# A change to a kernel

A Trainium2 kernel in raw Bass. Each change is traced through the code before it is run; then its result is given, and at the end why.

## The inputs

From the reference program:

~~~python
D_MODEL = 1024
BATCH = 1
SEQ = 512
DEPTH = 2
CHUNK = 64
Q_BLOCK = 128
EPS = 1e-6
N_A = (DEPTH + 1) // 2
N_B = DEPTH - N_A
D_FF = 2816
S5_GROUP = 16
S5_GROUPS = D_MODEL // S5_GROUP
S5_STATE = 64
S5_DT_MIN = 1e-3
S5_DT_MAX = 1e-1
MLA_HEADS = 8
NOPE_DIM = 128
ROPE_DIM = 64
V_DIM = 128
Q_LORA = 256
KV_LORA = 128
ROPE_BASE = 10000.0
kernel_name = "yoco_s5_mla_macaron_trunk"
~~~

The reference program's inputs, by name, type and shape:

~~~text
x: float32 [1, 512, 1024]
positions: int32 [1, 512]
norm_gains: float32 [2, 3, 1024]
ffn_w_in: float32 [2, 2, 1024, 5632]
ffn_w_out: float32 [2, 2, 2816, 1024]
s5_lambda_re: float32 [1, 64, 64]
s5_lambda_im: float32 [1, 64, 64]
s5_log_step: float32 [1, 64]
s5_b_re: float32 [1, 64, 64, 16]
s5_b_im: float32 [1, 64, 64, 16]
s5_c_re: float32 [1, 64, 16, 64]
s5_c_im: float32 [1, 64, 16, 64]
s5_d: float32 [1, 1024]
s5_w_glu: float32 [1, 1024, 2048]
kv_in_norm: float32 [1024]
w_dkv: float32 [1024, 192]
kv_latent_norm: float32 [128]
w_ukv: float32 [128, 2048]
mla_w_dq: float32 [1, 1024, 256]
mla_q_norm: float32 [1, 256]
mla_w_uq: float32 [1, 256, 1536]
mla_w_o: float32 [1, 1024, 1024]
final_norm: float32 [1024]
~~~

## The kernel

This version passes the check below. Parts that the changes do not touch are left out, as marked.

~~~python
import numpy as np
import concourse.bass as bass
from concourse import mybir
F32 = mybir.dt.float32
F32R = mybir.dt.float32r
I32 = mybir.dt.int32
ALU = mybir.AluOpType
ACT = mybir.ActivationFunctionType
AX = mybir.AxisListType
P = 128
SEQ = 512
D = 1024
DT = D // P
FF = 2816
FT = FF // P
HEADS = 8
QK_SCALE = float(1.0 / np.sqrt(192.0))
EPS = 1e-6
NEG = -3.0e38
GROUPS, GC, ST = 64, 16, 64
T = 8
STEPS = SEQ // T
GB = 8
BLOCKS = GROUPS // GB
M = T + 1
RING = 4
AHEAD = 3
FFN_PACKS = 3 * FT
HALF = FT // 2
FFN0A1 = 0
FFN0A2 = FFN0A1 + 3 * HALF
GLU = FFN0A2 + 3 * HALF
FFN0B = GLU + 2 * DT
KVD = FFN0B + FFN_PACKS
FFN1A = KVD + 2
DQ = FFN1A + FFN_PACKS
UKV = DQ + 2
UQ = UKV + 2
WO = UQ + 4
FFN1B = WO + DT
N_PACKS = FFN1B + FFN_PACKS
N_LOADS = N_PACKS
TILES = {FFN0A1: HALF, FFN0A2: HALF, FFN0B: FT, FFN1A: FT, FFN1B: FT}
F_BASE = {FFN0A1: 0, FFN0A2: HALF, FFN0B: FT, FFN1A: 2 * FT, FFN1B: 3 * FT}
X_BASE = {s: DT * i for i, s in enumerate((FFN0A1, FFN0A2, GLU, FFN0B, FFN1A, WO, FFN1B))}
H_BASE = {FFN0A1: 0, FFN0B: DT, KVD: 2 * DT, FFN1A: 3 * DT, DQ: 4 * DT, FFN1B: 5 * DT}
IN, OUT = range(2)
S5_STAGES = (FFN0A1, FFN0A2)
TURN_AT = {(FFN0A1, IN, 4): 0, (FFN0A1, IN, 7): 1, (FFN0A1, IN, 9): 2, (FFN0A1, OUT, 2): 3, (FFN0A1, OUT, 5): 4,
# ... lines 50 to 57 stand in the diff
ADDED = {n: ADD_OF[n] + {N_S5: DT - 3, N_FINAL: DT - 2}.get(n, DT - 1) for n in SUMS}
HALVES = (slice(0, SEQ // 2), slice(SEQ // 2, SEQ))
G_IN0A, G_S5, G_IN0B, G_KV, G_IN1A, G_DQ, G_IN1B, G_FIN = (8 * i for i in range(8))
C_LAT, C_QN, C_SGN, C_SGNR, C_INVF = 64, 65, 67, 68, 69
C_T8 = 70
N_COLS = C_T8 + T
O_B, O_COS, O_SIN, O_C, O_T = 0, 1024, 1536, 2048, 3072
OPS = 4096
def build(nc, xT, wstream, cols, consts, mask, pos, lam, bcd, dskip, out):
    ops_dram = nc.dram_tensor("s5_ops", [BLOCKS, P, OPS], F32, kind="Internal").ap()
    u_dram = nc.dram_tensor("s5_u", [DT, T, GC, GB, STEPS], F32, kind="Internal").ap()
    y_dram = nc.dram_tensor("s5_y", [DT, T, GC, GB, STEPS], F32, kind="Internal").ap()
    base = (nc.sbuf_base + 31) // 32 * 32
    def at(name, shape, dt, offset):
        return nc.alloc_sbuf_tensor_at(name, shape, dt, offset=base + offset)
    K = 1024
    o_x, o_h, o_g, o_w, o_raw, o_s = 0, 16 * K, 48 * K, 136 * K, 168 * K, 184 * K
    X = at("x_res", [P, DT, SEQ], F32, o_x)
    H = at("h_split", [P, DT, 2, SEQ], F32R, o_h)
    G = at("g_split", [P, FT, 2, SEQ], F32R, o_g)
    W = at("w_split", [P, RING, 2, 1024], F32R, o_w)
    RAW = at("w_raw", [P, RING, 1024], F32, o_raw)
    RSTD = at("rstd", [P, SEQ], F32, o_s)
    GT = at("gate", [P, SEQ], F32, o_s + 2 * K)
    UT = at("up", [P, SEQ], F32, o_s + 4 * K)
    ACC = at("sq_sum", [P, SEQ], F32, o_s + 6 * K)
    SQ = at("sq", [P, 2, SEQ], F32, o_s + 8 * K)
    CN = at("c_kv", [P, SEQ], F32, o_s + 12 * K)
    KR = at("k_rope", [P, SEQ], F32, o_s + 14 * K)
    COS = at("rope_cos", [P, SEQ], F32, o_s + 16 * K)
    SIN = at("rope_sin", [P, SEQ], F32, o_s + 18 * K)
    DIAG = at("rstd_diagonal", [P, 4, P], F32, o_s + 12 * K)
    o_c = o_s + 20 * K
    COLS = at("cols", [P, N_COLS], F32, o_c + 1312)
    SQ0 = at("first_sq", [P, DT, SEQ], F32, o_g)
    RT = at("rstd_by_step", [P, STEPS], F32, o_c + 1312 + 4 * N_COLS + 8)
    ONES = at("ones", [P, P], F32, o_c + 288)
    EYE = at("eye", [P, P], F32, o_c + 800)
    STAT = at("attn_stat", [P, 32], F32, o_c + 2080)
    R8 = at("r8", [P, GROUPS], F32, o_c + 2208)
    assert base + o_c + 2208 + 4 * GROUPS <= nc.sbuf_top
    t_at = [o_g + HALF * 4 * K]
    def tmp(name, shape, dt=F32):
        t = at(name, shape, dt, t_at[0])
        t_at[0] += (int(np.prod(shape[1:])) * 4 + 31) // 32 * 32
        assert t_at[0] <= o_w
        return t
    LAM = tmp("lam", [P, 3, GROUPS])
    PW = tmp("lam_pow", [P, 2, M, GROUPS])
    PWS = tmp("lam_pow_signed", [P, 2, M, GROUPS])
    PA = tmp("u64_pow", [P, 2, 8, GROUPS])
    PB = tmp("u8_pow", [P, 2, 8, GROUPS])
    EC = tmp("e_coef", [P, 2, GROUPS])
    BC = [tmp("bc_in_even", [P, 4, GB * GC]), at("bc_in_odd", [P, 4, GB * GC], F32, o_s + 16 * K)]
    CP = tmp("c_pow", [P, GB, M, GC])
    BP = tmp("b_pow", [P, GB, T, GC])
    OUTB = tmp("ops_out", [P, 2048])
    DS = tmp("d_skip", [GC, GROUPS])
    DI = tmp("d_eye", [GC, GB, GC])
    TM = tmp("s5_tmp", [P, GB * M * GC])
    KT = at("k_window", [GC, GB, 15, GC], F32, o_s + 6 * K)
    S6 = at("s5_small", [P, 24, GROUPS], F32, o_g + HALF * 4 * K - 24 * GROUPS * 4)
    POS = at("pos", [P, SEQ], I32, o_s + 14 * K)
    N_RING = 4
    HN = at("x_gained", [P, N_RING, T, STEPS], F32, o_s + 12 * K)
    UY = at("u_and_y", [P, GROUPS, STEPS], F32, o_h + 16 * K)
    SLOT = [at(f"op_slot{i}", [P, OPS], F32, o) for i, o in enumerate(
        (o_h, o_g + 48 * K, o_g + 64 * K, o_g, o_g + 16 * K, o_g + 32 * K))]
    N_SLOTS = len(SLOT)
    o_5 = o_g + 80 * K
    XS = at("state", [P, 2, GB, STEPS + 1], F32, o_5)
    ZS = [at("state_turned0", [P, SEQ], F32, o_5 + 2 * 2080), at("state_turned1", [P, SEQ], F32, o_s + 6 * K)]
    IC = [at(f"input_cos{i}", [P, SEQ], F32, o_s + o) for i, o in enumerate((2 * K, 16 * K))]
    ZC = [at(f"state_cos{i}", [P, SEQ], F32, o_s + o) for i, o in enumerate((12 * K, 18 * K))]
    YT = at("y_tokens", [P, DT, SEQ], F32, o_g + 64 * K)
    RR = at("r_of_steps", [P, GB, STEPS], F32, o_s)
    KN = at("k_nope", [P, HEADS, SEQ], F32, o_g)
    VV = at("v", [P, 4, HEADS * P], F32, o_g + 16 * K)
    QN = at("q_nope", [P, HEADS, SEQ], F32, o_g + 32 * K)
    QR = at("q_rope_and_rows", [P, HEADS, SEQ], F32, o_g + 48 * K)
# ... lines 138 to 166 left out
    s_g_hi, s_g_lo = sem("g_hi"), sem("g_lo")
# ... lines 168 to 198 left out
    FFNS = [FFN0A1, FFN0A2, FFN0B, FFN1A, FFN1B]
    BASE = {FFN0A1: 0, FFN0A2: 0, FFN0B: 4, FFN1A: 0, FFN1B: 0}
# ... lines 201 to 258 left out
    def turn_banks(place):
        return BASE[FFN0A1] + (4 if place == IN else 0)
# ... lines 261 to 292 left out
    with nc.Block() as block:
        @block.sync
        def _(sp):
# ... lines 296 to 324 left out
            def store_behind(stage, place, i):
                return stage + (2 * i + 3 if place == IN else 2 * TILES[stage] + out_end(stage, i)[0] + 1) + AHEAD + RING
            stores = {store_behind(*at): k for at, k in TAPS_AT.items()}
            table_stores = {store_behind(*at): k for at, k in TABLES_AT.items()}
            u_loads = {store_behind(FFN0A2, OUT, k + 2): k for k in range(3)}
# ... lines 330 to 347 left out
            sp.wait_ge(s_used, FFN0A2 + 3 * HALF)
# ... lines 349 to 379 left out
        def _(pool):
# ... lines 381 to 385 left out
            tt, ts = nc.gpsimd.tensor_tensor, nc.gpsimd.tensor_scalar
            def sum_squares(n, tiles=DT):
                for k in range(1, tiles):
                    pool.wait_ge(s_sq, SQ_OF[n] + k + 1)
                    if ADD_OF[n] + k > 1:
                        pool.wait_ge(s_sum, ADD_OF[n] + k - 1)
                    nc.gpsimd.tensor_tensor(ACC[:], ACC[:], SQ[:, k % 2, :], ALU.add).then_inc(s_sum, 1)
            def make_powers(k):
                first = k == 0
                def chan(ap):
                    return ap.rearrange("p (g c) -> p g c", g=GB)
                def power(tab, ri, n):
                    return (tab[:, ri, 0:n, block_groups(k)].rearrange("p m g -> p g m").unsqueeze(3)
                            .broadcast_to([P, GB, n, GC]))
                def spread(ap, n):
                    return chan(ap).unsqueeze(2).broadcast_to([P, GB, n, GC])
                tmc = TM[:].rearrange("p (g m c) -> p g m c", g=GB, m=M)
                tmb = TM[:, 0:GB * T * GC].rearrange("p (g m c) -> p g m c", g=GB, m=T)
                if k + 1 < BLOCKS:
                    pool.dma_start(BC[(k + 1) % 2][:], bcd[k + 1]).then_inc(s_bc[(k + 1) % 2], 16)
                bc = BC[k % 2]
                pool.wait_ge(s_bc[k % 2], 16 * (k // 2 + 1))
                tt(tmc, spread(bc[:, 3, :], M), power(PWS, 1, M), ALU.mult)
                if not first:
                    pool.wait_ge(s_turned, k)
                    pool.wait_ge(s_cpst, k * 16)
                tt(CP[:], spread(bc[:, 2, :], M), power(PWS, 0, M), ALU.mult).then_inc(s_cp, 1)
                pool.wait_ge(s_cp, k * 3 + 1)
                tt(CP[:], CP[:], tmc, ALU.subtract).then_inc(s_cp, 1)
                pool.wait_ge(s_cp, k * 3 + 2)
                tt(BP[:], spread(bc[:, 0, :], T), power(PW, 0, T), ALU.mult)
                tt(tmb, spread(bc[:, 1, :], T), power(PW, 1, T), ALU.mult).then_inc(s_cp, 1)
                pool.wait_ge(s_cp, k * 3 + 3)
                tt(BP[:], BP[:], tmb, ALU.subtract).then_inc(s_made, 1)
                pool.wait_ge(s_made, k + 1)
                pool.dma_start(ops_dram[k][:, O_C:O_T].rearrange("p (g n) -> p g n", g=GB),
                               CP[:, :, 1:M, :].rearrange("p g m c -> p g (m c)")).then_inc(s_cpst, 16)
            nc.gpsimd.memset(RSTD[:], 0.0).then_inc(s_warm, 1)
            pool.dma_start(ONES[:], consts[0]).then_inc(s_const, 16)
            pool.dma_start(EYE[:], consts[1]).then_inc(s_const, 16)
            pool.dma_start(DS[:], dskip).then_inc(s_const, 16)
            pool.dma_start(BC[0][:], bcd[0]).then_inc(s_bc[0], 16)
            for q, v in ((0, 1.0), (1, 0.0)):
                nc.gpsimd.memset(PW[:, q, 0, :], v)
                for tab in (PA, PB):
                    nc.gpsimd.memset(tab[:, q, 0, :], v)
            pool.wait_ge(s_args, 1)
            reduced(ts, tt, link, S6[:, 1, :], S6[:, 8, :], S6[:, 3, :]).then_inc(s_args, 1)
            pool.wait_ge(s_trig, 2)
            pool.wait_ge(s_expo, 2)
            link(ts(S6[:, 4, :], S6[:, 4, :], col(C_SGN), None, ALU.mult))
            tt(PW[:, 0, 1, :], S6[:, 7, :], S6[:, 5, :], ALU.mult)
            link(tt(PW[:, 1, 1, :], S6[:, 7, :], S6[:, 4, :], ALU.mult))
            pool.wait_ge(s_small, 1)
            lr, li, nr, ni = LAM[:, 0, :], S6[:, 13, :], S6[:, 14, :], PW[:, 1, 1, :]
            link(ts(nr, PW[:, 0, 1, :], -1.0, None, ALU.add))
            tt(S6[:, 17, :], nr, lr, ALU.mult)
            tt(S6[:, 18, :], ni, li, ALU.mult)
            tt(S6[:, 19, :], ni, lr, ALU.mult)
            link(tt(S6[:, 20, :], nr, li, ALU.mult))
            tt(S6[:, 17, :], S6[:, 17, :], S6[:, 18, :], ALU.add)
            link(tt(S6[:, 19, :], S6[:, 19, :], S6[:, 20, :], ALU.subtract))
            tt(EC[:, 0, :], S6[:, 17, :], S6[:, 15, :], ALU.mult)
            link(tt(EC[:, 1, :], S6[:, 19, :], S6[:, 15, :], ALU.mult))
            t1, t2 = TM[:, 0:256], TM[:, 256:512]
            powers(tt, link, PW, T, t1, t2)
            link(tt(PWS[:].rearrange("p a m g -> p (a m g)"), PW[:].rearrange("p a m g -> p (a m g)"),
                    col(C_SGN).broadcast_to([P, 2 * M * GROUPS]), ALU.mult))
            ec = [EC[:, ri, :].unsqueeze(1).broadcast_to([P, T, GROUPS]) for ri in range(2)]
            e1, e2 = (TM[:, 512 * q:512 * (q + 1)].rearrange("p (m g) -> p m g", m=T) for q in range(2))
            cmul(tt, link, PW[:, 0, 0:T, :], PW[:, 1, 0:T, :], PW[:, 0, 0:T, :], PW[:, 1, 0:T, :], ec[0], ec[1], e1, e2)
            make_powers(0)
            u1, u2, u4 = (S6[:, 5, :], S6[:, 4, :]), (S6[:, 9, :], S6[:, 10, :]), (S6[:, 11, :], S6[:, 12, :])
            squared(tt, link, u2, u1, t1, t2)
            squared(tt, link, u4, u2, t1, t2)
            squared(tt, link, (PB[:, 0, 1, :], PB[:, 1, 1, :]), u4, t1, t2)
            make_powers(1)
            powers(tt, link, PB, 7, t1, t2)
            make_powers(2)
            squared(tt, link, (PA[:, 0, 1, :], PA[:, 1, 1, :]), (PB[:, 0, 4, :], PB[:, 1, 4, :]), t1, t2)
# ... lines 466 to 471 stand in the diff
            pool.wait_ge(s_tabst, 16 * BLOCKS)
            pool.wait_ge(s_cpst, 16 * BLOCKS)
            for k in (1, 2):
                pool.dma_start(op_slot(k), ops_dram[k]).then_inc(s_slot[k], 16)
            pool.wait_ge(s_used, FFN0A2 + 2 * HALF)
            pool.dma_start(op_slot(0), ops_dram[0]).then_inc(s_slot[0], 16)
            sum_squares(N_S5, DT - 2)
            def scale_u(k):
                pool.wait_ge(s_uld[k], 16)
                uk = UY[:, k * GB:(k + 1) * GB, :]
                tt(uk, uk, RT[:].unsqueeze(1).broadcast_to([P, GB, STEPS]), ALU.mult).then_inc(s_un, 1)
            def cos(dst, src, k):
                cosb = op_slot(k)[:, O_COS:O_COS + 512]
                return tt(dst[k % 2][:], src, cosb, ALU.mult)
            def input_cos(k):
                pool.wait_ge(s_sc, k + 1)
                if k == 1:
                    pool.wait_ge(s_ust[6], 16)
                if k >= 2:
                    pool.wait_ge(s_z, k - 1)
                cos(IC, SQ[:, k % 2, :], k).then_inc(s_ic, 1)
            def state_cos(k):
                pool.wait_ge(s_z, k + 1)
                if k < 2:
                    pool.wait_ge(s_ust[4 + 3 * k], 16)
                if k >= 2:
                    pool.wait_ge(s_xs, k - 1)
                cos(ZC, ZS[k % 2][:], k).then_inc(s_zc, 1)
            pool.wait_ge(s_rstd, N_S5 + 1)
            scale_u(1)
            scale_u(2)
            input_cos(0)
            scale_u(3)
            input_cos(1)
            for k in range(BLOCKS):
                state_cos(k)
                if k + 2 < BLOCKS:
                    input_cos(k + 2)
                if k + 4 < BLOCKS:
                    scale_u(k + 4)
            pool.wait_ge(s_xs, BLOCKS)
            pool.dma_start(POS[:], pos).then_inc(s_pos, 16)
            sum_squares(N_IN0B)
            pool.wait_ge(s_pos, 16)
            link(nc.gpsimd.tensor_copy(SIN[:], POS[:]))
            link(ts(SIN[:], SIN[:], col(C_INVF), None, ALU.mult))
            reduced(ts, tt, link, SIN[:], CN[:], COS[:]).then_inc(s_ang, 1)
            pool.wait_ge(s_trig, 4)
            ts(SIN[:], SIN[:], col(C_SGNR), None, ALU.mult).then_inc(s_rope, 1)
            sum_squares(N_KV)
            sum_squares(N_DQ)
            pool.wait_ge(s_used, FFN1A + 3 * FT)
            for par in range(2):
                side = slice(64 * (1 - par), 64 * (1 - par) + 64)
                pool.dma_start(QR[side, par:HEADS:2, :], mask[0].unsqueeze(1).broadcast_to([64, HEADS // 2, SEQ])
                               ).then_inc(s_rows, 16)
            pool.wait_ge(s_cs_lo, 1)
            pool.wait_ge(s_sum, ADDED[N_DQ])
            nc.gpsimd.tensor_copy(CN[64:P, :], KR[64:P, :]).then_inc(s_kro, 1)
            pool.wait_ge(s_kro, 1)
            for par in range(2):
                side = slice(64 * (1 - par), 64 * (1 - par) + 64)
                pool.dma_start(KRP[par][side, :], mask[1]).then_inc(s_rows, 16)
            sum_squares(N_IN1B)
            sum_squares(N_FINAL, DT - 1)
        @block.scalar
        def _(act):
            def split(stage, j, i=None):
                c = stage + j + AHEAD
                if i is None and c >= N_PACKS:
                    return
                r = c % RING
                turn = c // RING + 1
                if i is None:
                    act.wait_ge(s_raw[r], 16 * turn)
                    if c >= RING:
                        act.wait_ge(s_used, c - RING + 1)
                else:
                    act.wait_ge(s_raw[r], i * 16 + 16 * turn)
                    act.wait_ge(s_used, i * 4 + (c - RING + 1))
# ... lines 552 to 565 left out
            def s5_input(k):
                act.wait_ge(s_x, X_BASE[FFN0A2] + k + 1)
# ... lines 568 to 594 left out
            def s5_ops(stage, place, i):
                if (stage, place, i) in TAPS_AT:
                    copy_ops(TAPS_AT[stage, place, i], place)
# ... lines 598 to 602 left out
            def ffn_in_loop(stage):
# ... lines 604 to 607 left out
                for f in range(1, TILES[stage] - 1):
# ... lines 609 to 611 left out
                    s5_ops(stage, IN, f)
# ... lines 613 to 620 left out
            def ffn_out(stage, follow=None, between=None):
                n = TILES[stage]
                s5_ops(stage, IN, n - 1)
# ... lines 624 to 628 left out
                for j in range(2, n):
                    if stage != FFN0A2:
                        split(stage, 2 * n + j)
                    for d in tiles_done(stage, j):
                        if follow:
                            follow(d)
                        s5_ops(stage, OUT, d)
                    if stage == FFN0A2 and j < n - 2:
# ... lines 637 to 660 left out
            split(FFN0A1, 2 - AHEAD)
            for k in range(DT):
                nc.scalar.activation(SQ0[:, k, :], X[:, k, :], ACT.Square).then_inc(s_sq0, 1)
            split(FFN0A1, 0)
            ffn_in(FFN0A1, N_IN0A, 1)
            ffn_out(FFN0A1)
            ffn_in(FFN0A2)
            ffn_out(FFN0A2, s5_input)
# ... lines 669 to 867 left out
        def _(dve):
# ... lines 869 to 873 left out
            tt, ts, stt = nc.vector.tensor_tensor, nc.vector.tensor_scalar, nc.vector.scalar_tensor_tensor
            def split(stage, j, i=None):
                c = stage + j + AHEAD
                if i is None and c >= N_PACKS:
                    return
                r = c % RING
                dve.wait_ge(s_hi, c + 1 if i is None else i * 4 + (c + 1))
                tt(W[:, r, 1, :], RAW[:, r, :], W[:, r, 0, :].bitcast(F32), ALU.subtract).then_inc(s_lo, 1)
            def gated(stage, f, par, packs_done):
                F = f + F_BASE[stage]
                gb, ub = in_banks(BASE[stage], par)
                dve.wait_ge(s_used, packs_done)
                if not (isinstance(F, int) and F == 0):
                    dve.wait_ge(s_g_lo, F)
                tt(GT[:], gb[:], RSTD[:], ALU.mult).then_inc(s_gate, 1)
                dve.wait_ge(s_silu, F + 1)
                tt(GT[:], GT[:], ub[:], ALU.mult).then_inc(s_read, 1)
                dve.wait_ge(s_g_hi, F + 1)
                tt(gt_part(f, 1), GT[:], gt_part(f, 0).bitcast(F32), ALU.subtract).then_inc(s_g_lo, 1)
            def h_lo(k, gains, dst, base):
                dve.wait_ge(s_h_hi, base + k + 1)
                stt(dst[:, k, 1, :], X[:, k, :], col(gains + k), dst[:, k, 0, :].bitcast(F32),
                    ALU.mult, ALU.subtract).then_inc(s_h_lo, 1)
            def mean_rcp(n, bank, width=D, dst=RSTD):
                dve.wait_ge(s_ssq, n + 1)
                link(ts(dst[:], bank[:], 1.0 / width, EPS, ALU.mult, ALU.add))
                nc.vector.reciprocal(dst[:], dst[:]).then_inc(s_rcp, 1)
            def block_tables(k, F):
                if k == 0:
                    dve.wait_ge(s_near, 1)
                else:
                    dve.wait_ge(s_tabst, k * 16)
                dve.wait_ge(s_g_lo, F + 1)
                gs = block_groups(k)
                ar, ai = (PA[:, ri, :, gs].rearrange("p a g -> p g a").unsqueeze(3).broadcast_to([P, GB, 8, 8])
                          for ri in range(2))
                br, bi = (PB[:, ri, :, gs].rearrange("p b g -> p g b").unsqueeze(2).broadcast_to([P, GB, 8, 8])
                          for ri in range(2))
                ct, st, v1, v2 = (ap.rearrange("p (g a b) -> p g a b", g=GB, a=8) for ap in (
                    OUTB[:, O_COS:O_COS + 512], OUTB[:, O_SIN:O_SIN + 512], GT[:], UT[:]))
                tt(v1, ai, bi, ALU.mult)
                tt(v2, ar, bi, ALU.mult)
                tt(ct, ar, br, ALU.mult)
                tt(st, ai, br, ALU.mult).then_inc(s_phase, 1)
                dve.wait_ge(s_phase, k * 2 + 1)
                tt(ct, ct, v1, ALU.subtract)
                tt(st, st, v2, ALU.add).then_inc(s_phase, 1)
                dve.wait_ge(s_phase, k * 2 + 2)
            def block_taps(k):
                link(tt(DI[:], DS[:, block_groups(k)].unsqueeze(2).broadcast_to([GC, GB, GC]),
                        EYE[0:GC, 0:GC].unsqueeze(1).broadcast_to([GC, GB, GC]), ALU.mult))
                dve.wait_ge(s_window, k + 1)
                tt(KT[:, :, T - 1, :], KT[:, :, T - 1, :], DI[:], ALU.add).then_inc(s_taps, 1)
            def s5_ops(stage, place, i):
                F = F_BASE[stage] + (i if place == IN else TILES[stage] - 1)
                if (stage, place, i) in TAPS_AT:
                    block_taps(TAPS_AT[stage, place, i])
                if (stage, place, i) in TABLES_AT:
                    block_tables(TABLES_AT[stage, place, i], F)
            def ffn_in_turn(stage, i):
                for a in range(2):
                    split(stage, 4 + 2 * a, i)
                    gated(stage, i * 2 + (1 + a), (1 + a) % 2, i * 4 + (stage + 4 + 2 * a))
                    split(stage, 4 + 2 * a + 1, i)
            def ffn_in_loop(stage):
                if stage not in S5_STAGES:
                    in_turns(dve, stage, ffn_in_turn)
                    return
                for f in range(1, TILES[stage] - 1):
                    split(stage, 2 * f + 2)
                    if stage == FFN0A1 and f == HALF - 2:
                        dve.wait_ge(s_made, 2)
                    gated(stage, f, f % 2, stage + 2 * f + 2)
                    split(stage, 2 * f + 3)
                    s5_ops(stage, IN, f)
            def ffn_in(stage, n=None, done=0):
                for j in range(done, 3):
                    split(stage, j)
                if n is not None:
                    mean_rcp(n, BK[(BASE[stage] + 4) % 8])
# ... lines 954 to 959 stand in the diff
                link(stt(UT[:], out_bank(stage, d)[:], 0.5, RSTD[:], ALU.mult, ALU.mult))
                tt(X[:, d, :], X[:, d, :], UT[:], ALU.add).then_inc(s_x, 1)
                dve.wait_ge(s_x, X_BASE[stage] + d + 1)
            def ffn_out(stage, follow=None, last=True):
                n = TILES[stage]
                split(stage, 2 * n)
                gated(stage, n - 1, (n - 1) % 2, stage + 2 * n)
                split(stage, 2 * n + 1)
                s5_ops(stage, IN, n - 1)
                for j in range(2, n):
                    if stage != FFN0A2:
                        split(stage, 2 * n + j)
                    for d in tiles_done(stage, j):
                        add_ffn(stage, d)
                        if follow and d >= 1:
                            follow(d - 1)
                        s5_ops(stage, OUT, d)
                    if stage == FFN0A2 and j < n - 2:
                        split(stage, 2 * n + j)
                if not last:
                    return
                if follow:
                    follow(DT - 2)
                add_ffn(stage, DT - 1)
                if follow:
                    follow(DT - 1)
            dve.wait_ge(s_early, 16 * 2)
            dve.wait_ge(s_expo, 1)
            link(tt(S6[:, 6, :], LAM[:, 0, :], S6[:, 0, :], ALU.mult))
            tt(S6[:, 1, :], LAM[:, 1, :], S6[:, 0, :], ALU.mult).then_inc(s_args, 1)
            dve.wait_ge(s_args, 1)
            ts(S6[:, 13, :], LAM[:, 1, :], col(C_SGN), None, ALU.mult)
            tt(S6[:, 15, :], LAM[:, 0, :], LAM[:, 0, :], ALU.mult)
            link(tt(S6[:, 16, :], LAM[:, 1, :], LAM[:, 1, :], ALU.mult))
            link(tt(S6[:, 15, :], S6[:, 15, :], S6[:, 16, :], ALU.add))
            nc.vector.reciprocal(S6[:, 15, :], S6[:, 15, :]).then_inc(s_small, 1)
            for k in range(DT):
                h_lo(k, G_IN0A, H, H_BASE[FFN0A1])
                if k == 0:
                    for r in range(2):
                        dve.wait_ge(s_half_hi, r + 1)
                        tt(W[:, r, 1, 0:512], RAW[:, r, 0:512], W[:, r, 0, 0:512].bitcast(F32),
                           ALU.subtract).then_inc(s_half_lo, 1)
                if k == 3:
                    for r in range(2):
                        dve.wait_ge(s_hi, r + 1)
                        tt(W[:, r, 1, 512:], RAW[:, r, 512:], W[:, r, 0, 512:].bitcast(F32), ALU.subtract).then_inc(s_lo, 1)
            split(FFN0A1, 2 - AHEAD)
            for k in range(1, DT):
                dve.wait_ge(s_sq0, k + 1)
                if k >= 2:
                    dve.wait_ge(s_sum0, k - 1)
                tt(UT[:], SQ0[:, 0, :] if k == 1 else UT[:], SQ0[:, k, :], ALU.add).then_inc(s_sum0, 1)
            split(FFN0A1, 0)
            mean_rcp(N_IN0A, BK[4])
            split(FFN0A1, 1)
            dve.wait_ge(s_rstd, N_IN0A + 1)
            gated(FFN0A1, 0, 0, FFN0A1 + 2)
            split(FFN0A1, 2)
            nc.vector.memset(KT[:, :, 0:T - 1, :], 0.0).then_inc(s_zero_taps, 1)
            dve.wait_ge(s_const, 16 * CONSTS)
            split(FFN0A1, 3)
            ffn_in_loop(FFN0A1)
            ffn_out(FFN0A1)
            ffn_in(FFN0A2)
            ffn_out(FFN0A2)
            dve.wait_ge(s_opdma, 16 * OPS_STORES * BLOCKS)
            dve.wait_ge(s_tabst, 16 * BLOCKS)
            dve.wait_ge(s_cpst, 16 * BLOCKS)
            nc.vector.memset(RR[:, :, 0:1], 0.0)
            nc.vector.memset(XS[:, :, :, 0:1], 0.0).then_inc(s_zero, 1)
            dve.wait_ge(s_ssq, N_S5 + 1)
            ut = UT[:].rearrange("p (j t) -> p j t", t=T)
            link(tt(ut, BK[BASE[FFN0A2]][:].rearrange("p (j t) -> p j t", t=T),
                    COLS[:, C_T8:C_T8 + T].unsqueeze(1).broadcast_to([P, STEPS, T]), ALU.mult))
            link(nc.vector.reduce_sum(RT[:], ut, AX.X))
            link(ts(RT[:], RT[:], 1.0 / D, EPS, ALU.mult, ALU.add))
            nc.vector.reciprocal(RT[:], RT[:]).then_inc(s_rcp, 1)
            dve.wait_ge(s_rstd, N_S5 + 1)
            dve.wait_ge(s_uld[0], 16)
# ... lines 1040 to 1239 left out
        def _(pe):
# ... lines 1241 to 1265 left out
            def first_pair(stage, base, src, wait):
                banks = in_banks(base, 0)
                for k in range(DT):
                    wait(k)
                    for q in range(2):
                        if k == 0 and stage == FFN0A1:
                            pe.wait_ge(s_half_lo, q + 1)
                        elif k == (4 if stage == FFN0A1 else 0):
# ... lines 1274 to 1303 left out
            def s5_ops(stage, place, i):
                if (stage, place, i) in TURN_AT:
                    turn_block(TURN_AT[stage, place, i], place)
# ... lines 1307 to 1310 left out
            def ffn_in(stage, src, wait, between=None, after=None, within=None):
# ... lines 1312 to 1321 left out
                for f in range(2, n):
                    pe.wait_ge(s_read, F_BASE[stage] + f - 1)
                    in_tile(stage, f, f % 2, base, src)
                    s5_ops(stage, IN, f)
            def ffn_out(stage, between=None, last=True):
                F, n = F_BASE[stage], TILES[stage]
                first = stage + 2 * n
                blocks = max((k for at, k in TURN_AT.items() if at[:2] == (stage, IN)), default=-1) + 1
                for d in range(DT if last else DT - 1):
# ... lines 1331 to 1336 left out
                    for f in range(n):
                        at, part = divmod(d * n + f, 8)
                        if d == 0:
                            pe.wait_ge(s_g_lo, F + f + 1)
# ... lines 1341 to 1349 left out
                    s5_ops(stage, OUT, d)
# ... lines 1351 to 1358 left out
            ffn_in(FFN0A1, H, lambda k: pe.wait_ge(s_h_lo, H_BASE[FFN0A1] + k + 1), within=first_stat)
            ffn_out(FFN0A1)
            ops_read(max(k for at, k in TURN_AT.items() if at[:2] == (FFN0A1, OUT)) + 1)
            ffn_in(FFN0A2, H, lambda k: None, after=lambda: pe.wait_ge(s_x, X_BASE[FFN0A1] + DT))
            ffn_out(FFN0A2)
            total = BK[BASE[FFN0A2]]
# ... lines 1365 to 1589 left out
def weight_stream(ffn_w_in, ffn_w_out, s5_w_glu, w_dkv, w_ukv, mla_w_dq, mla_w_uq, mla_w_o):
# ... lines 1591 to 1595 left out
    for at, layer, i, f0, f1 in ((FFN0A1, 0, 0, 0, HALF), (FFN0A2, 0, 0, HALF, FT), (FFN0B, 0, 1, 0, FT),
# ... lines 1597 to 1670 left out
~~~

## The check

Each version is built for the chip and then run in the instruction-level simulator with its race detector on. The run must end, and the outputs must be finite and agree with the reference within bounds. A version can fail by a data race, a semaphore race, a deadlock, NaN or inf, wrong values, a read of memory that it has not written, or a refusal by the build. The simulator fills memory that was never written with NaN and refuses most reads of bytes that still belong to an earlier tile.

## Change 1, to the kernel above

~~~diff
--- before.py
+++ after.py
@@ -46,12 +46,12 @@
 H_BASE = {FFN0A1: 0, FFN0B: DT, KVD: 2 * DT, FFN1A: 3 * DT, DQ: 4 * DT, FFN1B: 5 * DT}
 IN, OUT = range(2)
 S5_STAGES = (FFN0A1, FFN0A2)
-TURN_AT = {(FFN0A1, IN, 4): 0, (FFN0A1, IN, 7): 1, (FFN0A1, IN, 9): 2, (FFN0A1, OUT, 2): 3, (FFN0A1, OUT, 5): 4,
+TURN_AT = {(FFN0A1, IN, 4): 0, (FFN0A1, IN, 7): 1, (FFN0A1, IN, 9): 2, (FFN0A1, OUT, 3): 3, (FFN0A1, OUT, 6): 4,
            (FFN0A2, IN, 2): 5, (FFN0A2, IN, 5): 6, (FFN0A2, IN, 8): 7}
-TAPS_AT = {(FFN0A1, IN, 5): 0, (FFN0A1, IN, 8): 1, (FFN0A1, IN, 10): 2, (FFN0A1, OUT, 3): 3, (FFN0A1, OUT, 6): 4,
+TAPS_AT = {(FFN0A1, IN, 5): 0, (FFN0A1, IN, 8): 1, (FFN0A1, IN, 10): 2, (FFN0A1, OUT, 4): 3, (FFN0A1, OUT, 7): 4,
            (FFN0A2, IN, 3): 5, (FFN0A2, IN, 6): 6, (FFN0A2, IN, 9): 7}
-TABLES_AT = {(FFN0A1, OUT, 0): 0, (FFN0A1, OUT, 1): 1, (FFN0A1, OUT, 4): 2, (FFN0A2, IN, 1): 3, (FFN0A2, IN, 4): 4,
-             (FFN0A2, IN, 6): 5, (FFN0A2, IN, 8): 6, (FFN0A2, IN, 10): 7}
+TABLES_AT = {(FFN0A1, OUT, 2): 0, (FFN0A1, OUT, 5): 1, (FFN0A2, IN, 0): 2, (FFN0A2, IN, 1): 3, (FFN0A2, IN, 4): 4,
+             (FFN0A2, IN, 7): 5, (FFN0A2, IN, 8): 6, (FFN0A2, OUT, 1): 7}
 N_IN0A, N_S5, N_IN0B, N_KV, N_LAT, N_DQ, N_IN1B, N_FINAL = range(8)
 SUMS = {N_S5: (0, 0), N_IN0B: (8, 5), N_KV: (16, 12), N_DQ: (24, 19), N_IN1B: (32, 26), N_FINAL: (40, 33)}
 SQ_OF, ADD_OF = ({n: v[q] for n, v in SUMS.items()} for q in range(2))
@@ -466,6 +466,7 @@
             powers(tt, link, PA, 7, t1, t2)
             nc.gpsimd.memset(TM[:, 0:8], 0.0).then_inc(s_near, 1)
             pool.wait_ge(s_near, 1)
+            pool.wait_ge(s_g_lo, HALF)
             for k in range(3, BLOCKS):
                 make_powers(k)
             pool.wait_ge(s_opdma, 16 * OPS_STORES * BLOCKS)
@@ -954,6 +955,8 @@
                     dve.wait_ge(s_rstd, n + 1)
                 gated(stage, 0, 0, stage + 2)
                 split(stage, 3)
+                if stage == FFN0A2:
+                    s5_ops(stage, IN, 0)
                 ffn_in_loop(stage)
             def add_ffn(stage, d):
                 wait_acc(dve, stage, d)
~~~

### Trace

1. The diff, in order.
 - `TURN_AT`: blocks 3 and 4 move from (FFN0A1, OUT, 2) and (OUT, 5) to (OUT, 3) and (OUT, 6).
 - `TAPS_AT`: blocks 3 and 4 move from (OUT, 3) and (OUT, 6) to (OUT, 4) and (OUT, 7). Touches KT, DI, `s_taps`, `s_window`.
 - `TABLES_AT`: block 0 to OUT 2, block 1 to OUT 5, block 2 to (FFN0A2, IN, 0), block 5 to IN 7, block 7 to (FFN0A2, OUT, 1). Touches OUTB, GT, UT, `s_phase`, `s_tabst`.
 - Pool: `pool.wait_ge(s_g_lo, HALF)` before `make_powers(3)`.
 - Vector `ffn_in`: `s5_ops(stage, IN, 0)` for FFN0A2.

2. The Pool wait. HALF is 22 // 2 = 11. `gated` adds one to `s_g_lo` per tile; the first FFN half has tiles 0 to 10, so 11 arrives after `gated(stage, n - 1, ...)`. Could Vector be waiting on Pool before that? Its printed waits are `dve.wait_ge(s_made, 2)` at f = 9 and the one on `s_const`, whose DMAs Pool issues at its start, and `make_powers(0)` and `(1)` precede the new wait. `s_near` is raised before it as well. Turn block 2 at IN 9 needs `make_powers(2)`, also earlier. No cycle passes through this line.

3. The table of block 2 at (FFN0A2, IN, 0). `F` = 11 + 0, and `dve.wait_ge(s_g_lo, F + 1)` asks for 12, which the preceding `gated(stage, 0, 0, stage + 2)` supplies. GT and UT serve as scratch; that gated call has finished with GT by then, and the two `s_phase` waits end the products and the subtract/add before the next `gated` rewrites GT. Its increments reach 2k + 2 = 6 in block order.

4. The stores of the tables. FFN0A2 = 33. With 8 parts per pack and 11 tiles per output, tile d ends in pack (11(d + 1) - 1) // 8: d = 1 gives 2, d = 2 gives 4, d = 5 gives 8. `store_behind` gives 0 + 22 + 4 + 1 + 7 = 34, then 38, then 33 + 3 + 7 = 43, 45, 51, 57, 59 and 33 + 22 + 2 + 8 = 65. The keys rise with the block. Block 3's `dve.wait_ge(s_tabst, 48)` needs the store at 43, behind pack 39's slot, which `split(stage, 3)` precedes on Vector. That ordering holds on the printed lines.

5. Which OUT indices does Vector visit? Its `ffn_out` runs `for j in range(2, n)`, and for each `d in tiles_done(stage, j)` calls `add_ffn(stage, d)` and `s5_ops(stage, OUT, d)`. After the loop come `add_ffn(stage, DT - 1)` and `follow(DT - 1)`, with no `s5_ops`. Could `tiles_done` still yield d = 7? Its body is left out. But then `add_ffn` would run twice for tile 7, adding the FFN output to X twice and raising `s_x` nine times, while `X_BASE` steps by DT = 8 per stage. The early `return` under `not last`, paired with PE's `DT if last else DT - 1`, says the same. The loop covers d = 0 to 6.

6. So OUT 3, 4, 5, 6 and 2 are visited, but the new key `(FFN0A1, OUT, 7): 4` is not. Vector never runs `block_taps(4)`: no skip addition to KT for block 4, and one `s_taps` increment is lost. The old key was OUT 6, which was visited. The Scalar loop has the same `tiles_done` form for its `copy_ops(4)`; its tail is left out.

7. What waits on the missing work? The queue of stores is built from the dict, not from visits: `stores = {store_behind(*at): k ...}` puts block 4 at 22 + 11 + 1 + 7 = 41. The wait in that store is left out, but it must follow the copied taps. If it waits there, about pack 40 or 41 onward is held. Vector's next taps, block 5, stand at (FFN0A2, IN, 3), behind packs up to 33 + 9 = 42, which need those loads. Increments for block 5 thus cannot come to relieve block 4's wait.

8. If Scalar did run block 4, the store of block 4 would find one tap increment short, and the counting waits by block (`dve.wait_ge(s_window, k + 1)` on Vector is of this style) would stand in the same chain. If it also skipped, the store has no source count. Both Vector and Pool later demand `16 * OPS_STORES * BLOCKS` on `s_opdma`, all eight blocks.

9. The remaining new place, table 7 at (FFN0A2, OUT, 1), is inside the visited range, before the 67 of the first `u_loads`.

10. Ranking: the unvisited OUT 7 is certain on every schedule and loses counted increments before FFN0A2 can proceed. Wrong values would need every unseen wait to be satisfied without block 4, which the per-block counts make unlikely. The forecast is that the run stalls on a semaphore that never reaches its value.

Verdict before the run: it deadlocks (chance of passing: 4 in 100).

### Result

The version deadlocked.

~~~text
DeadlockException: Deadlock detected!
simulate(): machine quiescent with 8 timeline(s) still parked — deadlock:
  Core 0: PE waits for ACT, ACT waits for PE.
  The program has branches, so an instruction said to be still to come may never run.
  Core 0: PE is stuck at I-5484 (EventSemaphore, just before kernel.py:1246): taps_in_window (Sem190) is 4 and must be >= 5. ACT I-1304 (Activation, kernel.py:590) would add 1, but comes 30 instructions after I-1257, where ACT is stuck; 2 more instructions would add to it.
  Core 0: ACT is stuck at I-1257 (Activation, kernel.py:553): pack_used (Sem167) is 33 and must be >= 34. PE I-5530 (Matmult, kernel.py:1248) would add 1, but comes 45 instructions after I-5484, where PE is stuck; 153 more instructions would add to it.
  Core 0: PL is stuck at I-779 (EventSemaphore, just before kernel.py:412): ops_turned (Sem200) is 5 and must be >= 6. PE I-5654 (Matmult, kernel.py:1304) would add 1, but comes 162 instructions after I-5484, where PE is stuck; 2 more instructions would add to it.
  Core 0: DVE is stuck at I-2897 (TensorTensor, kernel.py:882): pack_hi (Sem165) is 37 and must be >= 38. ACT I-1257 (Activation, kernel.py:553) would add 1, but ACT is stuck at it; 152 more instructions would add to it.
  Core 0: SP is stuck at I-256 (DMACopy, kernel.py:336): pack_lo (Sem166) is 37 and must be >= 38. DVE I-2897 (TensorTensor, kernel.py:882) would add 1, but DVE is stuck at it; 152 more instructions would add to it.
~~~

## Trying a fix

Steps 5 to 7 found it: `(FFN0A1, OUT, 7): 4` is never visited. `taps_in_window` stays 4 where PE needs 5; ACT I-1304 would add only beyond I-1257, stuck on `pack_used` 33 of 34. OUT 6 is the only visited place not before block 4's turn in that half.

~~~diff
--- before.py
+++ after.py
@@ -49,5 +49,5 @@
 TURN_AT = {(FFN0A1, IN, 4): 0, (FFN0A1, IN, 7): 1, (FFN0A1, IN, 9): 2, (FFN0A1, OUT, 3): 3, (FFN0A1, OUT, 6): 4,
            (FFN0A2, IN, 2): 5, (FFN0A2, IN, 5): 6, (FFN0A2, IN, 8): 7}
-TAPS_AT = {(FFN0A1, IN, 5): 0, (FFN0A1, IN, 8): 1, (FFN0A1, IN, 10): 2, (FFN0A1, OUT, 4): 3, (FFN0A1, OUT, 7): 4,
+TAPS_AT = {(FFN0A1, IN, 5): 0, (FFN0A1, IN, 8): 1, (FFN0A1, IN, 10): 2, (FFN0A1, OUT, 4): 3, (FFN0A1, OUT, 6): 4,
            (FFN0A2, IN, 3): 5, (FFN0A2, IN, 6): 6, (FFN0A2, IN, 9): 7}
 TABLES_AT = {(FFN0A1, OUT, 2): 0, (FFN0A1, OUT, 5): 1, (FFN0A2, IN, 0): 2, (FFN0A2, IN, 1): 3, (FFN0A2, IN, 4): 4,
~~~

Scalar and Vector now handle block 4 in their loops, giving the fifth window count before FFN0A2. Turn and taps share OUT 6, but PE reaches the turn after tile 6, whose last pack is 31. The store moves to pack 39, so it holds back only loads from 40 on. The remaining risks are left-out Scalar waits that assume a later place, and a second fault among the moved tables, hidden until now; both look small. Chance of passing: 86 in 100.

The patched version deadlocked.

~~~text
DeadlockException: Deadlock detected!
simulate(): machine quiescent with 34 timeline(s) still parked — deadlock:
  core 0 I-1404: parked on SemWait { wait: SyncWait { sync_type: semaphore, id: 122, ant_name: Some("tables_stored"), wait_mode: sem_ge_imm, wait_value: Some(128), wait_reg: None }, receive_overhead_ns: 8 }
  core 0 I-1405: parked on DeviceAcquire { device: Engine { engine: Activation, component: WAIT_STAGE }, role: OTHER, parts: DeviceParts { mask: 65535, mode: 0 } }
  core 0 I-1407: parked on DeviceAcquire { device: Engine { engine: Activation, component: WAIT_STAGE }, role: OTHER, parts: DeviceParts { mask: 65535, mode: 0 } }
  core 0 I-3099: parked on SemWait { wait: SyncWait { sync_type: semaphore, id: 165, ant_name: Some("pack_hi"), wait_mode: sem_ge_imm, wait_value: Some(61), wait_reg: None }, receive_overhead_ns: 7 }
[cut]
~~~

### A second try, on top of the first

The first fault is gone: the run is past FFN0A1, and a second that it hid shows, in a message cut off. An Activation instruction waits for `tables_stored` 128, all eight stores. Another waits for `pack_hi` 61, so pack 60 is unsplit: likely Vector's `split(stage, 2 * n + 2)`, as 33 + 24 + 3 = 60. `(FFN0A2, OUT, 1): 7` puts the last store at 33 + 22 + 2 + 1 + 7 = 65. Load 65 reuses the slot of pack 61, whose split comes after pack 60's. Scalar splits pack 60 only behind `follow(0)`, where the wait likely stands in left-out `s5_input`: a cycle. The last store must lie behind load 63 or earlier. OUT 0 gives 64, needing pack 60; IN 10 gives 63, needing pack 59, split before the loop. IN 9 holds taps 7.

~~~diff
--- before.py
+++ after.py
@@ -52,5 +52,5 @@
            (FFN0A2, IN, 3): 5, (FFN0A2, IN, 6): 6, (FFN0A2, IN, 9): 7}
 TABLES_AT = {(FFN0A1, OUT, 2): 0, (FFN0A1, OUT, 5): 1, (FFN0A2, IN, 0): 2, (FFN0A2, IN, 1): 3, (FFN0A2, IN, 4): 4,
-             (FFN0A2, IN, 7): 5, (FFN0A2, IN, 8): 6, (FFN0A2, OUT, 1): 7}
+             (FFN0A2, IN, 7): 5, (FFN0A2, IN, 8): 6, (FFN0A2, IN, 10): 7}
 N_IN0A, N_S5, N_IN0B, N_KV, N_LAT, N_DQ, N_IN1B, N_FINAL = range(8)
 SUMS = {N_S5: (0, 0), N_IN0B: (8, 5), N_KV: (16, 12), N_DQ: (24, 19), N_IN1B: (32, 26), N_FINAL: (40, 33)}
~~~

Vector visits IN 10 in `ffn_out` after splitting pack 59, so load 63 and the eighth table store need nothing behind Scalar's wait. Block 6's store, at 59, is already free then, and `s_g_lo` has reached the required 22. The stores of blocks 2 to 6 passed in the last run. What remains is a race or wrong value later on, as that run never came to the S5 scan; nothing moved reaches it. Chance of passing: 92 in 100.

The patched version passed the check.

The move of block 4's taps was run alone and took the run past the first deadlock; the move of block 7's table was run only on top of it. Nothing was run on a chip. The patch cures the faults by putting two keys back where the kernel above has them, block 4's taps at OUT 6 and block 7's table at IN 10; the other moves of change 1 stay. "IN 9 holds taps 7" rules nothing out: the kernel above keeps taps 6 and table 5 both at IN 6. The second try guessed at `s5_input`, at `tiles_done` and at Scalar's splits, which are left out. Both `ffn_out` loops still skip OUT 7.

## Why change 1 failed

The first rule comes from the code: a key of `TAPS_AT` does its work only if the engine calls `s5_ops` with it. Vector finishes tile 7 after the loop, with no `s5_ops`. The same tails stand in the kernel above, protected because no key names OUT 7.

The second fault has a rule of its own. A store placed in the queue of pack loads must not stand behind a load that needs a split which comes after a wait for that same store. The kernel above kept the last table store behind load 63, early enough. The message gives the wait for all eight stores, and the passing run bears out the place; that the wait stands in Scalar's `follow` is likely, since its body is left out.

A chip would hang too: the Trainium skill's page on hangs lists unsatisfiable semaphore waits as a cause.

The trace in hindsight. The forecast was right. Step 5 decided it: the loop covers d = 0 to 6. Step 6 drew the missing `block_taps(4)` from it.

Step 7 has a false count: "behind packs up to 33 + 9 = 42". `split(stage, 2 * f + 3)` at f = 3 has c = 33 + 9 + 3 = 45. Its guess that block 4's store holds "pack 40 or 41 onward" is low, since that store stands behind load 41, and is not the reported route: PE itself waits for a fifth tap copy. The trace passed over the printed `ops_read` line.

Step 9 missed the second fault. It tested table 7 only for a visited place and for a store before 67, not against the waits for all eight stores, one of which likely stands in left-out Scalar lines. Step 4 had the store's place, 65, right.

The first result settles that Scalar skipped block 4, and that Pool got past the new `s_g_lo` wait, since it is parked later, on `ops_turned`. The patched version keeps that wait.

To carry over. When work is moved to a new key of a table that several engines look up, check that each engine visits that key, last trip included; a skipped key loses its semaphore increments. Then check that a store queued behind a load can be issued before any engine that the load depends on waits for that store.
